# A change to a kernel

A Trainium2 kernel in Tile for eight cores. Each change is traced through the code before it is run; then its result is given, and at the end why.

## The inputs

From the reference program:

~~~python
D_MODEL = 1024
BATCH = 1
SEQ = 256
DEPTH = 2
GRID_W = 64
CTX_LEN = 256
N_Q_HEADS = 8
N_KV_HEADS = 2
HEAD_DIM = 128
ATTN_WIDTH = N_Q_HEADS * HEAD_DIM
KV_WIDTH = N_KV_HEADS * HEAD_DIM
ROPE_AXIS_DIM = HEAD_DIM // 2
ROPE_THETA = 10000.0
Q_BLOCK = 128
SGU_GROUPS = 8
SGU_WIDTH = 512
SGU_CHUNK = 128
FOURIER_GROUPS = 4
FOURIER_WIDTH = 512
N_BRANCHES = 3
FFN_HIDDEN = -(-8 * D_MODEL // (3 * 256)) * 256
Q_END = ATTN_WIDTH
K_END = Q_END + KV_WIDTH
V_END = K_END + KV_WIDTH
SGU_END = V_END + 2 * SGU_WIDTH
FOURIER_END = SGU_END + FOURIER_WIDTH
IN_WIDTH = FOURIER_END + N_BRANCHES * D_MODEL
DEEPNORM_ALPHA = (2 * DEPTH) ** 0.25
DEEPNORM_BETA = (8 * DEPTH) ** -0.25
LN_EPS = 1e-6
RMS_EPS = 1e-6
kernel_name = 'hybrid_gated_attn_gmlp_fourier_dit_block'
_drawn_inputs = setup_float32
def setup_float32(seed: int = 0) -> dict:
    key = jax.random.key(0)
    ks = jax.random.split(key, 24)
    f32 = jnp.float32
    L, D = DEPTH, D_MODEL
    def nrm(k, shape, scale):
        return jax.random.normal(k, shape, f32) * scale
    return {
        'x': nrm(ks[0], (BATCH, SEQ, D), 1.0),
        'c': nrm(ks[1], (BATCH, D), 1.0),
        'ctx': nrm(ks[2], (BATCH, CTX_LEN, D), 1.0),
        'c_ctx': nrm(ks[3], (D,), 1.0),
        'w_ada': nrm(ks[4], (L, D, 6 * D), D ** -0.5),
        'b_ada': nrm(ks[5], (L, 6 * D), 0.01),
        'w_in': nrm(ks[6], (L, D, IN_WIDTH), D ** -0.5),
        'q_gain': 1.0 + nrm(ks[7], (L, HEAD_DIM), 0.02),
        'k_gain': 1.0 + nrm(ks[8], (L, HEAD_DIM), 0.02),
        'sgu_ln_g': 1.0 + nrm(ks[9], (L, SGU_WIDTH), 0.02),
        'sgu_ln_b': nrm(ks[10], (L, SGU_WIDTH), 0.02),
        'w_spatial': nrm(ks[11], (L, SGU_GROUPS, SGU_CHUNK, SGU_CHUNK), SGU_CHUNK ** -0.5),
        'b_spatial': 1.0 + nrm(ks[12], (L, SGU_GROUPS, SGU_CHUNK), 0.02),
        'w_br_attn': nrm(ks[13], (L, ATTN_WIDTH, D), ATTN_WIDTH ** -0.5),
        'w_br_sgu': nrm(ks[14], (L, SGU_WIDTH, D), SGU_WIDTH ** -0.5),
        'w_br_fourier': nrm(ks[15], (L, FOURIER_WIDTH, D), FOURIER_WIDTH ** -0.5),
        'w_out': nrm(ks[16], (L, D, D), D ** -0.5 * DEEPNORM_BETA),
        'ln1_g': 1.0 + nrm(ks[17], (L, D), 0.02),
        'ln1_b': nrm(ks[18], (L, D), 0.02),
        'w_up': nrm(ks[19], (L, D, 2 * FFN_HIDDEN), D ** -0.5),
        'w_down': nrm(ks[20], (L, FFN_HIDDEN, D), FFN_HIDDEN ** -0.5 * DEEPNORM_BETA),
        'ln2_g': 1.0 + nrm(ks[21], (L, D), 0.02),
        'ln2_b': nrm(ks[22], (L, D), 0.02),
    }
def setup_float32(seed=0):
    import zlib
    import numpy as np
    out = dict(_drawn_inputs(seed))
    spreads = {}
    factors = {'ctx': 5.416,
     'b_ada': 5.879,
     'q_gain': 22.561,
     'k_gain': 23.517,
     'sgu_ln_g': 23.731,
     'sgu_ln_b': 25.307,
     'b_spatial': 25.374}
    for name, (base, spread) in spreads.items():
        noise = np.random.default_rng([zlib.crc32(name.encode()), seed]).standard_normal(out[name].shape)
        drawn = base * np.exp(spread * noise) if base else spread * noise
        out[name] = __import__('jax').numpy.asarray(drawn.astype(out[name].dtype))
    for name, factor in factors.items():
        out[name] = (out[name] * factor).astype(out[name].dtype)
    return out
def setup_inputs():
    return {k: jnp.asarray(v).astype(jnp.bfloat16) for k, v in setup_float32(0).items()}
~~~

## The kernel

This version passes the check below. Parts that the changes do not touch are left out, as marked.

~~~python
import math
import ml_dtypes
import numpy as np
import concourse.bass as bass
from concourse import mybir
from concourse.kernels.custom_comms.mesh import tile_mesh_allgather_device, tile_mesh_alltoall_device
G8 = [list(range(8))]
ALL = ("core_a", "core_b", "hbm")
BF = mybir.dt.bfloat16
F32 = mybir.dt.float32
I32 = mybir.dt.int32
ACT = mybir.ActivationFunctionType
OP = mybir.AluOpType
AX = mybir.AxisListType
ALPHA = 4.0 ** 0.25
HID = 352
# ... lines 17 to 32 left out
def _tables():
# ... lines 34 to 42 left out
    rope = cs.reshape(2, 128, 2, 128).transpose(1, 0, 2, 3)
    a = 2 * np.pi * np.outer(np.arange(128), np.arange(128)) / 128
    chan = np.concatenate([np.cos(a), -np.sin(a)], axis=1) / np.sqrt(128.0)
    b = 2 * np.pi * np.outer(t, t) / 256
    tok = np.stack([np.cos(b), np.sin(b)], axis=1) / np.sqrt(256.0)
    tok = tok.reshape(2, 128, 2, 2, 128).transpose(3, 1, 0, 2, 4)
    return rope, chan, tok
class Stream:
    pass
def kernel(tc, ins, outs):
    nc = tc.nc
    out = outs[0]
# ... lines 55 to 68 stand in the diff
        cst = es.enter_context(tc.tile_pool(name="cst", bufs=1))
        wk = es.enter_context(tc.tile_pool(name="wk", bufs=2))
        w1 = es.enter_context(tc.tile_pool(name="w1", bufs=1))
        pz = es.enter_context(tc.tile_pool(name="pz", bufs=1, space=bass.MemoryType.PSUM))
# ... lines 73 to 83 left out
        mm = PE.matmul
        hist = []
        depth = [4]
        def wdma(dst, src):
            d = nc.sync.dma_start(out=dst, in_=src)
            if len(hist) >= depth[0]:
                tc.add_manual_dep(d.ins, hist[-depth[0]].ins.name, mybir.DependencyInfo(mybir.DependencyClass.Sync, mybir.DependencyReason.DATA), reason="pace")
            hist.append(d)
            return d
        def adma(dst, src):
            return nc.scalar.dma_start(out=dst, in_=src)
        def sdma(dst, src):
            return nc.sync.dma_start(out=dst, in_=src)
        def load(shape, src, name, dt=BF, how=wdma, pool=None, tag=None):
            t = (pool or cst).tile(shape, dt, name=name, tag=tag or name)
            how(t[:], src)
            return t
        w_in = ins["w_in"]
        Ws = [Stream(), Stream()]
        def blk(l, dst, off, n, pieces=2):
            src = w_in[l, :, bass.ds(off, n)].rearrange("(k p) f -> p k f", p=128)
# ... lines 105 to 123 left out
        def load_g(l):
            Ws[l].g = []
            for b in range(3):
                t = cst.tile([128, 8, 128], BF, name=f"wg{l}{b}")
                blk(l, t[:], pid * 128 + 3072 + 1024 * b, 128)
                Ws[l].g.append(t)
        def load_br(l):
            W = Ws[l]
            W.brf = load([128, 4, 128], ins["w_br_fourier"][l].rearrange("(k p) f -> p k f", p=128), f"wbrf{l}")
            W.brs = cst.tile([128, 8, 128], BF, name=f"wbrs{l}")
            for h in range(2):
                wdma(W.brs[64 * h:64 * h + 64], ins["w_br_sgu"][l].rearrange("(k p) f -> p k f", p=64))
            W.bra = cst.tile([128, 8, 128], BF, name=f"wbra{l}")
            src = ins["w_br_attn"][l].rearrange("(k p) f -> p k f", p=128)
# ... lines 138 to 140 left out
        def load_up(l):
            W = Ws[l]
            W.up = [cst.tile([128, 8, HID], BF, name=f"wup{l}{h}") for h in range(2)]
# ... lines 144 to 146 left out
        def load_down(l):
            W = Ws[l]
            W.down = cst.tile([128, 3, 1024], BF, name=f"wdown{l}")
            src = ins["w_down"][l, 0:256, :].rearrange("(k p) f -> p k f", p=128)
            wdma(W.down[:, 0, :], src[:, 0])
            wdma(W.down[:, 1, :], src[:, 1])
            wdma(W.down[0:96, 2, :], ins["w_down"][l, 256:352, :])
        def load_ada(l, c0, n, name, **k):
            t = (k.pop("pool", None) or cst).tile([128, n], BF, name=name, tag=k["tag"])
            for i in range(0, n, 1024):
                wdma(t[:, i:i + 1024], ins["w_ada"][l, :, c0 + i:c0 + i + 1024])
            return t
# ... lines 159 to 167 stand in the diff
        sdma(cc[:, 0:1], ins["c"].rearrange("o p -> p o"))
        sdma(cc[:, 1:2], ins["c_ctx"].rearrange("(p o) -> p o", o=1))
        xraw = w1.tile([128, 2, 1024], BF, name="xraw", tag="aallx")
        for n in range(2):
# ... lines 172 to 210 stand in the diff
        MAGIC = float(0x5F3759DF)
        def rsqrt(dst, var, eps, n, tag):
            xe = wk.tile([128, n], F32, name="rs_xe", tag=tag + "xe")
            V.tensor_scalar(out=xe[:], in0=var, scalar1=eps, scalar2=None, op0=OP.add)
            y = wk.tile([128, n], F32, name="rs_y", tag=tag + "y")
            V.tensor_scalar(out=y[:].bitcast(I32), in0=xe[:].bitcast(I32), scalar1=-0.5, scalar2=MAGIC, op0=OP.mult, op1=OP.add)
            t = wk.tile([128, n], F32, name="rs_t", tag=tag + "t")
            for it in range(2):
                V.tensor_tensor(out=t[:], in0=y[:], in1=y[:], op=OP.mult)
                V.scalar_tensor_tensor(out=t[:], in0=t[:], scalar=-0.5, in1=xe[:], op0=OP.mult, op1=OP.mult)
                V.scalar_tensor_tensor(out=dst if it == 1 else y[:], in0=t[:], scalar=1.5, in1=y[:], op0=OP.add, op1=OP.mult)
# ... lines 222 to 228 stand in the diff
        X.raw, C.raw = xraw, craw
        def ln_pre_stats(s):
            st = cst.tile([128, 2, 2, 6], F32, name=f"st{s.n}")
            s.ag = cst.tile([128, 2, 2], F32, name=f"ag{s.n}")
            s.rs = cst.tile([128, 2], F32, name=f"rs0{s.n}")
            for n in range(2):
                for h in range(2):
                    V.bn_stats(out=st[:, n, h, :], in_=s.raw[:, n, 512 * h:512 * h + 512])
            for n in range(2):
                V.bn_aggr(out=s.ag[:, n, :], in_=st[:, n, :, :].rearrange("p a b -> p (a b)"))
            rsqrt(s.rs[:], s.ag[:, :, 1], 1e-6, 2, "r2")
        def ln_pre_stats_act(s):
            s.ag = cst.tile([128, 2, 2], F32, name=f"ag{s.n}")
            s.rs = cst.tile([128, 2], F32, name=f"rs0{s.n}")
            sm = cst.tile([128, 2, 2], F32, name=f"sm0{s.n}")
            jk = w1.tile([128, 1024], BF, name="jk", tag="sndc")
# ... lines 245 to 269 stand in the diff
        def own_state():
            for s in (X, C):
# ... lines 272 to 278 stand in the diff
            V.tensor_copy(dst[:], tp[:])
        mod = [cst.tile([128, 48, 2], F32, name=f"mod{l}") for l in range(2)]
        mpend = []
        def mod_mm(l, wt, b0, b1):
            n = (b1 - b0) * 2
            ps = bank("modps")
            for b in range(b0, b1):
                mm(ps[:, 2 * (b - b0):2 * (b - b0) + 2], lhsT=wt[:, (b - b0) * 128:(b - b0 + 1) * 128], rhs=sil[:], start=True, stop=True)
            snd = w1.tile([128, n], F32, name="mods", tag="mods")
            S.copy(out=snd[:], in_=ps[:, :n])
            rcv = w1.tile([128, 8, n], F32, name="modr", tag="modr")
            tile_mesh_allgather_device(tc, rcv[:], snd[:], "R p f -> S p R f", replica_groups=G8, stream="m")
            mpend.append((l, b0, b1, rcv))
        def mod_fin():
            l, b0, b1, rcv = mpend.pop(0)
            m = mod[l][:, b0:b1, :].rearrange("p b c -> p (b c)")
            V.tensor_reduce(out=m, in_=rcv[:].rearrange("p r f -> p f r"), axis=AX.X, op=OP.add)
            V.tensor_tensor(out=mod[l][:, b0:b1, :], in0=mod[l][:, b0:b1, :],
                            in1=bada[:, l * 48 + b0:l * 48 + b1].unsqueeze(2).to_broadcast([128, b1 - b0, 2]), op=OP.add)
            for v in range(6):
                lo, hi = v * 8, v * 8 + 8
                if lo >= b0 and hi <= b1:
                    if v in (1, 4):
                        V.tensor_scalar(out=mod[l][:, lo:hi, :], in0=mod[l][:, lo:hi, :], scalar1=1.0, scalar2=None, op0=OP.add)
                    elif v in (2, 5):
# ... lines 304 to 328 stand in the diff
            q = L[l]
# ... lines 330 to 363 stand in the diff
                s.zv, s.zk = z[:, :, 0:128], z[:, :, 128:256]
        def sumsq(ss, z, j):
            sq = wk.tile([128, 128], BF, name="sq", tag="sqj")
            for n in range(2):
                S.activation(out=sq[:], in_=z[:, n, :], func=ACT.Square, scale=128.0 ** -0.5, accum_out=ss[:, j, n:n + 1])
        def k_out(s, l, qk, rr):
            q = L[l]
# ... lines 371 to 377 stand in the diff
            S.copy(out=L[l].v[:, 2 * s.i:2 * s.i + 2, :], in_=s.zv)
# ... lines 379 to 385 stand in the diff
            s.rq = w1.tile([128, 2], F32, name="rq", tag="rq" + s.n)
# ... lines 387 to 396 stand in the diff
            t1 = w1.tile([128, 2, 256], F32, name="t1", tag="t1")
            t2 = w1.tile([128, 2, 256], F32, name="t2", tag="t2")
            zin = s.z[:, :, 128:384]
            cg, sg = (t[:].rearrange("p n a d -> p n (a d)") for t in (q.cg, q.sg))
            V.tensor_tensor(out=t1[:], in0=zin, in1=cg, op=OP.mult)
# ... lines 402 to 412 stand in the diff
            rr = w1.tile([128, 2], F32, name="rr1", tag="rr1")
            z = s.zq if a else s.zk
            sumsq(ss, z, 0)
            qk = w1.tile([128, 2, 2, 128], BF, name="qk", tag="qk")
            V.tensor_tensor(out=qk[:, :, a], in0=z, in1=K.gains[l][:, a:a + 1].to_broadcast([128, 2, 128]), op=OP.mult)
            if a:
                q_out(s, qk)
            rsqrt(rr[:], ss[:, 0], 1e-6, 2, "rk")
            if a:
                q_scale(s, rr[:])
# ... lines 423 to 438 stand in the diff
            tile_mesh_allgather_device(tc, s.vall[:].rearrange("p r a b -> p r (a b)"), s.vst[:].rearrange("p a b -> p (a b)"), "R p f -> S p R f", replica_groups=G8, stream=s.n)
        def fourier_a(s, l):
            W = Ws[l]
# ... lines 442 to 448 stand in the diff
            s.fT = wk.tile([128, 256], BF, name="fT", tag="fT")
            S.copy(out=s.fT[:], in_=ps[:, 0:256])
        def fourier_c(s, l):
            fT = s.fT
# ... lines 453 to 471 stand in the diff
            V.tensor_tensor(out=vn[:], in0=vn[:], in1=q.sln[:, 0:1, :].to_broadcast([128, 2, 64]), op=OP.mult)
            vb = w1.tile([128, 2, 64], BF, name="vb", tag="vb")
            V.tensor_tensor(out=vb[:], in0=vn[:], in1=q.sln[:, 1:2, :].to_broadcast([128, 2, 64]), op=OP.add)
            ps = bank("mixps")
            mm(ps[:, 0:128], lhsT=q.wspT[:], rhs=vb[:].rearrange("p n f -> p (n f)"), start=True, stop=True)
# ... lines 477 to 484 stand in the diff
            q = L[l]
            s.k0, s.nk = (0, 512) if s.i == 0 else (256, 256)
            nk = s.nk
            s.sc = zbank("sps")
            for n in range(2):
                mm(s.sc[:, n, 0:nk], lhsT=s.qT[:, 128 * n:128 * n + 128], rhs=q.kT[:, s.k0:s.k0 + nk], start=True, stop=True)
            mx = wk.tile([128, 2], F32, name="mx", tag="mx")
            nb = wk.tile([128, 2], F32, name="nb", tag="nb")
            s.pe = w1.tile([128, 2, 512], BF, name="pexp", tag="pexp")
            s.sm = wk.tile([128, 2], F32, name="sm", tag="sm")
            for n in range(2):
                V.tensor_reduce(out=mx[:, n:n + 1], in_=s.sc[:, n, 0:nk], axis=AX.X, op=OP.max)
                V.scalar_tensor_tensor(out=nb[:, n:n + 1], in0=mx[:, n:n + 1], scalar=-1.0, in1=s.rq[:, n:n + 1], op0=OP.mult, op1=OP.mult)
                S.activation(out=s.pe[:, n, 0:nk], in_=s.sc[:, n, 0:nk], func=ACT.Exp, bias=nb[:, n:n + 1], scale=s.rq[:, n:n + 1], accum_out=s.sm[:, n:n + 1])
        def att_p(s, l):
            q = L[l]
            nk, nt = s.nk, s.nk // 128
            pT = w1.tile([128, 4, 256], BF, name="pT", tag="pT")
# ... lines 503 to 512 stand in the diff
            a = w1.tile([128, 256], BF, name="aT", tag="aT" + s.n)
# ... lines 514 to 526 stand in the diff
            pfa = bank("mf")
            s.pfa = pfa
            for j in range(4):
                mm(pfa[:, 0:256], lhsT=W.brf[:, j, :], rhs=s.gfall[:, 2 * j:2 * j + 2, 128:256], start=(j == 0), stop=(j == 3))
# ... lines 531 to 535 left out
            m2 = wk.tile([128, 256], BF, name="m2", tag="m2")
# ... lines 537 to 541 left out
        def merge_b(s, l):
            W = Ws[l]
# ... lines 544 to 549 left out
        def scatter(s, lhs_tiles, rhs_tiles):
            snd = w1.tile([128, 8, 256], BF, name="snd", tag="snd" + s.n)
            nk = len(lhs_tiles)
            for n in range(2):
                for h in range(2):
                    ps = bank("dps")
# ... lines 556 to 562 left out
            s.rcv = w1.tile([128, 8, 256], BF, name="rcv", tag="rcv" + s.n)
            tile_mesh_alltoall_device(tc, s.rcv[:], snd[:], "R (S i) m f -> S (m i) R f", replica_groups=G8, stream=s.n)
        epsr = cst.tile([128, 2], F32, name="epsr")
        P.memset(epsr[:, 0:1], 0.0)
        P.memset(epsr[:, 1:2], 256e-6)
        def ln_stats(s, y, st):
            c = 4 * s.i
# ... lines 570 to 609 stand in the diff
            l2, v2 = (l, 3) if v == 2 else (l + 1, 0)
            shift, scale = mv(l2, v2, s.i), mv(l2, v2 + 1, s.i)
            tp = tbank("xn_t", [128, 2, 128])
            hh = w1.tile([128, 32, 8], BF, name="hh", tag="hh" + s.n)
# ... lines 614 to 628 stand in the diff
            for i, (o, w) in enumerate(KH):
# ... lines 630 to 636 stand in the diff
                V.tensor_tensor(out=hid[0:w, i, :], in0=ps[0:w, 256:512], in1=t[0:w], op=OP.mult)
            scatter(s, [hid[0:w, i, :] for i, (o, w) in enumerate(KH)], [W.down[0:w, i, :] for i, (o, w) in enumerate(KH)])
        sil = cst.tile([128, 2], BF, name="sil")
        silt = cst.tile([128, 2], F32, name="silt")
# ... lines 641 to 688 stand in the diff
        load_f(1)
        load_g(1)
        load_br(1)
        load_up(1)
        load_down(1)
# ... lines 694 to 700 stand in the diff
        mod_mm(1, ada1a, 0, 16)
        mod_mm(1, ada1b, 16, 48)
        mod_fin()
        mod_fin()
        ln_update(X, 0, 5)
        ffn(C, 0)
        layer_consts(1)
# ... lines 708 to 721 stand in the diff
        c_qk(1, 0)
        att_s(X, 1)
        merge_a(X, 1)
        att_p(X, 1)
        merge_b(X, 1)
        ln_update(X, 1, 2)
        ffn(X, 1)
        fin = ln_update(X, 1, 5, last=True)
# ... lines 730 to 735 left out
~~~

## The check

Each version is built for the chip and then run in the instruction-level simulator with its race detector on. The run must end, and the outputs must be finite and agree with the reference within bounds. A version can fail by a data race, a semaphore race, a deadlock, NaN or inf, wrong values, a read of memory that it has not written, or a refusal by the build. The simulator fills memory that was never written with NaN and refuses most reads of bytes that still belong to an earlier tile. Tile gives a tile its slot at its first write; tiles of one tag take their slots in the order in which the code first writes them, while other ready work may be reordered; a deadlock over slots is found when the kernel is built.

## Change 1, to the kernel above

~~~diff
--- before.py
+++ after.py
@@ -55,14 +55,14 @@
     V, S, P, PE = nc.vector, nc.scalar, nc.gpsimd, nc.tensor
     rope_np, chan_np, tok_np = _tables()
     bf = ml_dtypes.bfloat16
-    rope_d = nc.inline_tensor(np.ascontiguousarray(rope_np).astype(np.float32), name="rope_t")
-    chan_d = nc.inline_tensor(np.ascontiguousarray(chan_np).astype(bf), name="chan_t")
-    tok_d = nc.inline_tensor(np.ascontiguousarray(tok_np).astype(bf), name="tok_t")
-    id_d = nc.inline_tensor(np.eye(128).astype(bf), name="ident_b")
-    idf_d = nc.inline_tensor(np.eye(128).astype(np.float32), name="ident_f")
     j = np.arange(128)
     tokid = (j // 64) * 16 + j % 16
-    blk_d = nc.inline_tensor(np.ascontiguousarray((tokid[:, None] == tokid[None, :]) / 1024.0).astype(np.float32), name="blk_f")
+    blk_np = (tokid[:, None] == tokid[None, :]) / 1024.0
+    f32_np = np.concatenate([rope_np.reshape(128, 512), np.eye(128), blk_np], axis=1)
+    b16_np = np.concatenate([np.eye(128), chan_np], axis=1)
+    f32_d = nc.inline_tensor(np.ascontiguousarray(f32_np).astype(np.float32), name="f32_t")
+    b16_d = nc.inline_tensor(np.ascontiguousarray(b16_np).astype(bf), name="b16_t")
+    tok_d = nc.inline_tensor(np.ascontiguousarray(tok_np).astype(bf), name="tok_t")
     pid = nc.sync.partition_id()
     from contextlib import ExitStack
     with ExitStack() as es:
@@ -159,9 +159,7 @@
         def own_load(i, n):
             t = cst.tile([128, 256], BF, name=f"own{i}")
             src = ins[n][0, bass.ds(pid * 32, 32), :].rearrange("(i n) (q f) -> n q i f", n=2, q=4)
-            for m in range(2):
-                for q in range(4):
-                    sdma(t[64 * m + 16 * q:64 * m + 16 * q + 16, :], src[m, q])
+            sdma(t[:], src)
             return t
         K = Stream()
         cc = cst.tile([128, 2], BF, name="cc")
@@ -172,39 +170,41 @@
             sdma(xraw[:, n], ins["x"][0, 128 * n:128 * n + 128, :])
         ada0a = w1.tile([128, 2048], BF, name="ada0a", tag="rcvx")
         sdma(ada0a[:], ins["w_ada"][0, :, 0:2048])
-        ident = load([128, 128], id_d[:], "ident", how=adma)
+        b16 = load([128, 384], b16_d[:], "b16", how=adma)
+        ident, K.chan = b16[:, 0:128], b16[:, 128:384]
         brow = load([96, 128], ins["b_ada"].rearrange("l (k p) -> (l k) p", p=128), "brow", how=adma)
-        K.rope = load([128, 2, 2, 128], rope_d[:], "rope", F32, how=adma)
-        K.gains, K.sgw = [], []
-        for l in range(2):
-            t = cst.tile([128, 2, 128], BF, name=f"gain{l}")
-            for i, n in enumerate(["k_gain", "q_gain"]):
-                adma(t[:, i, :], ins[n][l:l + 1, :].to_broadcast([128, 128]))
-            K.gains.append(t)
-        for l in range(2):
-            t = cst.tile([128, 2, 64], BF, name=f"sglnrow{l}")
-            for i, n in enumerate(["sgu_ln_g", "sgu_ln_b"]):
-                adma(t[:, i, :], ins[n][l:l + 1, :].to_broadcast([128, 64]))
-            wsp = load([128, 128], ins["w_spatial"][l, 0], f"wsp{l}", how=adma)
-            bsp = load([128, 1], ins["b_spatial"][l].rearrange("o p -> p o"), f"bsp{l}", how=adma)
-            K.sgw.append((t, wsp, bsp))
+        f32t = load([128, 768], f32_d[:], "f32t", F32, how=adma)
+        K.rope = f32t[:, 0:512].rearrange("p (n e d) -> p n e d", n=2, e=2)
+        K.identf, K.blk = f32t[:, 512:640], f32t[:, 640:768]
+        gains = cst.tile([128, 2, 2, 128], BF, name="gains")
+        for i, n in enumerate(["k_gain", "q_gain"]):
+            adma(gains[:, :, i, :], ins[n][:, :].unsqueeze(0).to_broadcast([128, 2, 128]))
+        K.gains = [gains[:, 0], gains[:, 1]]
         craw = cst.tile([128, 2, 1024], BF, name="craw", tag="slot0")
         for n in range(2):
             wdma(craw[:, n], ins["ctx"][0, 128 * n:128 * n + 128, :])
         load_tok(0, "vkqus", 1)
         load_f(0)
-        K.chan = load([128, 256], chan_d[:], "chan", how=sdma)
+        sgln = cst.tile([128, 2, 2, 64], BF, name="sgln")
+        for i, n in enumerate(["sgu_ln_g", "sgu_ln_b"]):
+            sdma(sgln[:, :, i, :], ins[n][:, :].unsqueeze(0).to_broadcast([128, 2, 64]))
+        wsp = load([128, 2, 128], ins["w_spatial"].rearrange("l o p f -> p (l o) f"), "wsp", how=sdma)
+        bsp = cst.tile([128, 2], BF, name="bsp")
+        for l in range(2):
+            sdma(bsp[:, l:l + 1], ins["b_spatial"][l].rearrange("o p -> p o"))
+        K.sgw = [(sgln[:, l], wsp[:, l], bsp[:, l:l + 1]) for l in range(2)]
+        load_g(0)
         K.tokc = cst.tile([128, 2, 2, 128], BF, name="tokc")
         sdma(K.tokc[:], tok_d[bass.ds(pid % 2, 1)].rearrange("o p a b c -> p (o a) b c"))
-        load_g(0)
         ada0b = load_ada(0, 2048, 4096, "ada0b", tag="slot1")
-        K.identf = load([128, 128], idf_d[:], "identf", F32, how=sdma)
-        K.blk = load([128, 128], blk_d[:], "blkm", F32, how=sdma)
-        K.lnrow = cst.tile([64, 128], BF, name="lnrow")
-        for i, n in enumerate(["ln1_g", "ln1_b", "ln2_g", "ln2_b"]):
-            sdma(K.lnrow[16 * i:16 * i + 16], ins[n].rearrange("l (k p) -> (l k) p", p=128))
         depth[0] = 3
         load_br(0)
+        lnr = cst.tile([128, 2, 4, 256], BF, name="lnr")
+        for i, n in enumerate(["ln1_g", "ln1_b", "ln2_g", "ln2_b"]):
+            for l in range(2):
+                src = ins[n][l].rearrange("(q f) -> q f", q=4).unsqueeze(1).to_broadcast([4, 16, 256])
+                for m in range(2):
+                    sdma(lnr[64 * m:64 * m + 64, l, i, :], src)
         K.own = [own_load(0, "x"), own_load(1, "ctx")]
         load_up(0)
         load_down(0)
@@ -222,7 +222,7 @@
         stp = pst.tile([128, 512], F32, name="stp")
         def warm(n):
             for _ in range(n):
-                mm(stp[:, 128:512], lhsT=ident[:], rhs=ident[:].unsqueeze(1).to_broadcast([128, 3, 128]), start=True, stop=True)
+                mm(stp[:, 128:512], lhsT=ident, rhs=ident.unsqueeze(1).to_broadcast([128, 3, 128]), start=True, stop=True)
         X, C = Stream(), Stream()
         X.i, C.i = 0, 1
         X.n, C.n = "x", "c"
@@ -245,25 +245,34 @@
             for n in range(2):
                 S.activation(out=jk[:], in_=s.raw[:, n, :], func=ACT.Identity, scale=1.0 / 1024, accum_out=sm[:, 0, n:n + 1])
                 S.activation(out=jk[:], in_=s.raw[:, n, :], func=ACT.Square, scale=1.0 / 32, accum_out=sm[:, 1, n:n + 1])
-            V.tensor_copy(s.ag[:, :, 0], sm[:, 0, :])
-            V.tensor_tensor(out=s.ag[:, :, 1], in0=sm[:, 0, :], in1=sm[:, 0, :], op=OP.mult)
-            V.tensor_tensor(out=s.ag[:, :, 1], in0=sm[:, 1, :], in1=s.ag[:, :, 1], op=OP.subtract)
-            rsqrt(s.rs[:], s.ag[:, :, 1], 1e-6, 2, "r2")
+            s.sm = sm
+        def ln_pre_pool(s):
+            sm, m2 = s.sm, cst.tile([128, 2], F32, name="m2")
+            mh = cst.tile([128, 2], F32, name="mh")
+            P.memset(mh[:], -0.5)
+            P.tensor_tensor(out=m2[:], in0=sm[:, 0, :], in1=sm[:, 0, :], op=OP.mult)
+            P.tensor_tensor(out=m2[:], in0=sm[:, 1, :], in1=m2[:], op=OP.subtract)
+            P.tensor_scalar(out=m2[:], in0=m2[:], scalar1=1e-6, scalar2=None, op0=OP.add)
+            P.tensor_tensor(out=s.rs[:], in0=m2[:], in1=mh[:], op=OP.pow)
+            s.xn = w1.tile([128, 2, 1024], BF, name="xn", tag="gfall" + s.n)
+            for n in range(2):
+                P.tensor_scalar(out=s.xn[:, n, :], in0=s.raw[:, n, :], scalar1=sm[:, 0, n:n + 1], scalar2=s.rs[:, n:n + 1], op0=OP.subtract, op1=OP.mult)
         def ln_pre_xn(s):
             s.xn = w1.tile([128, 2, 1024], BF, name="xn", tag="gfall" + s.n)
             for n in range(2):
                 V.tensor_scalar(out=s.xn[:, n, :], in0=s.raw[:, n, :], scalar1=s.ag[:, n, 0:1], scalar2=s.rs[:, n:n + 1], op0=OP.subtract, op1=OP.mult)
         def h_first(s):
-            s.h = w1.tile([128, 256, 8], BF, name="h0", tag="hall" + s.n)
+            h0 = w1.tile([128, 2, 256, 4], BF, name="h0", tag="hall" + s.n)
+            s.hk = lambda k, a=0, b=256: h0[:, k // 4, a:b, k % 4]
             for n in range(2):
                 tp = tbank("h_t", [128, 8, 128])
                 for k in range(8):
-                    PE.transpose(tp[:, k, :], s.xn[:, n, k * 128:(k + 1) * 128], ident[:])
-                for k in range(8):
-                    o = s.h[:, 128 * n:128 * n + 128, k]
+                    PE.transpose(tp[:, k, :], s.xn[:, n, k * 128:(k + 1) * 128], ident)
+                for k in (0, 4, 1, 5, 2, 6, 3, 7):
+                    o = h0[:, k // 4, 128 * n:128 * n + 128, k % 4]
                     i = tp[:, k, :]
                     sc, sh = mod[0][:, 8 + k, s.i:s.i + 1], mod[0][:, k, s.i:s.i + 1]
-                    if n:
+                    if k >= 4:
                         S.activation(out=o, in_=i, func=ACT.Identity, bias=sh, scale=sc)
                     else:
                         V.tensor_scalar(out=o, in0=i, scalar1=sc, scalar2=sh, op0=OP.mult, op1=OP.add)
@@ -272,7 +281,6 @@
                 s.x = cst.tile([128, 256], F32, name=f"state{s.n}")
                 S.copy(out=s.x[:], in_=K.own[s.i][:])
         bada = cst.tile([128, 96], F32, name="bada")
-        lnv = cst.tile([128, 64], F32, name="lnv")
         def colvec(dst, rows, n):
             tp = tbank("cv", [128, n])
             PE.transpose(tp[:], rows[:], ident[0:n, 0:n])
@@ -304,25 +312,20 @@
                         V.tensor_scalar(out=mod[l][:, lo:hi, :], in0=mod[l][:, lo:hi, :], scalar1=0.5, scalar2=None, op0=OP.mult)
         def mv(l, v, c):
             return mod[l][:, 8 * v:8 * v + 8, c]
-        def lncol(i, l):
-            return lnv[:, 16 * i + 8 * l:16 * i + 8 * l + 8]
         rows = {}
         def rowvec(key, tag, col):
             e = w1.tile([128, 2, 2, 4, 16], F32, name="rv_e", tag="rv_e")
             for h in range(2):
-                P.tensor_copy(e[:, h], col[:, h::2].unsqueeze(1).unsqueeze(3).to_broadcast([128, 2, 4, 16]))
+                S.copy(out=e[:, h], in_=col[:, h::2].unsqueeze(1).unsqueeze(3).to_broadcast([128, 2, 4, 16]))
             ps = bank("rv_p")
             for h in range(2):
-                PE.transpose(ps[:, 128 * h:128 * h + 128], e[:, h].rearrange("p n q i -> p (n q i)"), K.identf[:])
+                PE.transpose(ps[:, 128 * h:128 * h + 128], e[:, h].rearrange("p n q i -> p (n q i)"), K.identf)
             t = cst.tile([128, 256], F32, name="row" + tag, tag=tag)
             S.copy(out=t[:], in_=ps[:, 0:256])
             rows[key] = t
         def gate_rows(l, v):
             for s in (X, C) if l == 0 else (X,):
                 rowvec((l, s.n, v), f"gr{s.n}{v}", mv(l, v, s.i))
-        def ln_rows(l, which):
-            for i in which:
-                rowvec((l, i), f"lnr{i}", lncol(i, l))
         L = [Stream(), Stream()]
         def layer_consts(l):
             g = K.gains[l]
@@ -330,34 +333,35 @@
             q.cg = cst.tile([128, 2, 2, 128], F32, name=f"cg{l}", tag="cg")
             q.sg = cst.tile([128, 2, 2, 128], F32, name=f"sg{l}", tag="sg")
             for n in range(2):
-                P.tensor_tensor(out=q.cg[:, n], in0=K.rope[:, n, 0:1, :].to_broadcast([128, 2, 128]), in1=g[:], op=OP.mult)
+                P.tensor_tensor(out=q.cg[:, n], in0=K.rope[:, n, 0:1, :].to_broadcast([128, 2, 128]), in1=g, op=OP.mult)
                 for e in range(2):
                     P.tensor_tensor(out=q.sg[:, n, :, e::2], in0=K.rope[:, n, 1:2, e::2].to_broadcast([128, 2, 64]), in1=g[:, :, (1 - e)::2], op=OP.mult)
             t, wsp, bsp = K.sgw[l]
             q.wspT = cst.tile([128, 128], BF, name=f"wspT{l}")
             q.bsp = cst.tile([128, 1], F32, name=f"bspf{l}")
-            P.tensor_scalar(out=q.bsp[:], in0=bsp[:], scalar1=0.5, scalar2=None, op0=OP.mult)
+            P.tensor_scalar(out=q.bsp[:], in0=bsp, scalar1=0.5, scalar2=None, op0=OP.mult)
             q.sln = t
             q.kT = cst.tile([128, 512], BF, name=f"kT{l}")
             q.v = cst.tile([128, 4, 128], BF, name=f"v{l}")
         def wsp_prep(l):
             tp = tbank("wsp_t", [128, 128])
-            PE.transpose(tp[:], K.sgw[l][1][:], ident[:])
+            PE.transpose(tp[:], K.sgw[l][1], ident)
             S.mul(out=L[l].wspT[:], in_=tp[:], mul=0.5)
+        KO = [(0, 4, 1, 5, 2, 6, 3, 7), tuple(range(8))]
         def z_mm(s, l):
             W = Ws[l]
             z = zbank("ztok")
             for n in range(2):
-                for k in range(8):
-                    mm(z[:, n, :], lhsT=s.h[:, 128 * n:128 * n + 128, k], rhs=W.tok[:, k, :], start=(k == 0), stop=(k == 7))
+                for k in KO[l]:
+                    mm(z[:, n, :], lhsT=s.hk(k, 128 * n, 128 * n + 128), rhs=W.tok[:, k, :], start=(k == KO[l][0]), stop=(k == KO[l][7]))
             s.zv, s.zk, s.zq, s.zs = (z[:, :, 128 * i:128 * i + 128] for i in range(4))
             s.z = z
         def z_half(s, l, half):
             W = Ws[l]
             z = bank("zhalf")[:].rearrange("p (n f) -> p n f", n=2)
             for n in range(2):
-                for k in range(8):
-                    mm(z[:, n, :], lhsT=s.h[:, 128 * n:128 * n + 128, k], rhs=W.tok[:, k, 256 * half:256 * half + 256], start=(k == 0), stop=(k == 7))
+                for k in KO[l]:
+                    mm(z[:, n, :], lhsT=s.hk(k, 128 * n, 128 * n + 128), rhs=W.tok[:, k, 256 * half:256 * half + 256], start=(k == KO[l][0]), stop=(k == KO[l][7]))
             if half:
                 s.zq, s.zs = z[:, :, 0:128], z[:, :, 128:256]
             else:
@@ -371,7 +375,7 @@
             tp = tbank("k_t", [128, 2, 128])
             for n in range(2):
                 V.tensor_scalar(out=qk[:, n, 0, :], in0=qk[:, n, 0, :], scalar1=rr[:, n:n + 1], scalar2=None, op0=OP.mult)
-                PE.transpose(tp[:, n, :], qk[:, n, 0, :], ident[:])
+                PE.transpose(tp[:, n, :], qk[:, n, 0, :], ident)
             kc = 256 * s.i
             S.copy(out=q.kT[:, kc:kc + 256], in_=tp[:].rearrange("p n d -> p (n d)"))
         def v_out(s, l):
@@ -379,7 +383,7 @@
         def q_out(s, qk):
             tp = tbank("q_t", [128, 2, 128])
             for n in range(2):
-                PE.transpose(tp[:, n, :], qk[:, n, 1, :], ident[:])
+                PE.transpose(tp[:, n, :], qk[:, n, 1, :], ident)
             s.qT = w1.tile([128, 256], BF, name="qT", tag="qT" + s.n)
             S.copy(out=s.qT[:], in_=tp[:].rearrange("p n d -> p (n d)"))
         def q_scale(s, rr):
@@ -387,10 +391,11 @@
             V.tensor_scalar(out=s.rq[:], in0=rr, scalar1=128.0 ** -0.5, scalar2=None, op0=OP.mult)
         def flat(t):
             return t.rearrange("p a b -> p (a b)")
-        def z_qk(l):
+        def z_qk(l, joint):
             s, q = X, L[l]
-            ss = wk.tile([128, 2, 2], F32, name="ss", tag="ss")
-            rr = w1.tile([128, 2, 2], F32, name="rr", tag="rr")
+            m = 3 if joint else 2
+            ss = wk.tile([128, m, 2], F32, name="ss", tag="ss")
+            rr = w1.tile([128, m, 2], F32, name="rr", tag="rr")
             sumsq(ss, s.zk, 0)
             sumsq(ss, s.zq, 1)
             qk = w1.tile([128, 2, 2, 128], BF, name="qk", tag="qk")
@@ -402,11 +407,22 @@
             for e in range(2):
                 V.tensor_tensor(out=t2[:, :, e::2], in0=zin[:, :, (1 - e)::2], in1=sg[:, :, e::2], op=OP.mult)
             V.tensor_tensor(out=qk[:].rearrange("p n a d -> p n (a d)"), in0=t1[:], in1=t2[:], op=OP.add)
-            rsqrt(flat(rr[:]), flat(ss[:]), 1e-6, 4, "rq")
             q_out(s, qk)
+            if joint:
+                sumsq(ss, C.zk, 2)
+                qkc = w1.tile([128, 2, 1, 128], BF, name="qkc", tag="qkc")
+            sgu_pre_a(s)
+            if joint:
+                V.tensor_tensor(out=qkc[:, :, 0], in0=C.zk, in1=K.gains[l][:, 0:1].to_broadcast([128, 2, 128]), op=OP.mult)
+            rsqrt(flat(rr[:]), flat(ss[:]), 1e-6, 2 * m, f"rq{m}")
             k_out(s, l, qk, rr[:, 0])
+            if joint:
+                k_out(C, l, qkc, rr[:, 2])
             q_scale(s, rr[:, 1])
+            sgu_pre_b(s)
             v_out(s, l)
+            if joint:
+                v_out(C, l)
         def c_qk(l, a):
             s = C
             ss = wk.tile([128, 1, 2], F32, name="ss1", tag="ss1")
@@ -423,16 +439,17 @@
             else:
                 k_out(s, l, qk, rr)
                 v_out(s, l)
-        def sgu_pre(s, l):
+        def sgu_pre_a(s):
             z = s.zs
-            s.vst = w1.tile([128, 2, 6], F32, name="vst", tag="vst" + s.n)
-            a = wk.tile([128, 2, 128], F32, name="ga", tag="ga")
+            a = s.ga = wk.tile([128, 2, 128], F32, name="ga", tag="ga")
             S.activation(out=a[:], in_=z, func=ACT.Square)
             V.tensor_scalar(out=a[:], in0=a[:], scalar1=0.044715, scalar2=1.0, op0=OP.mult, op1=OP.add)
             V.tensor_tensor(out=a[:], in0=z, in1=a[:], op=OP.mult)
             S.activation(out=a[:], in_=a[:], func=ACT.Tanh, scale=math.sqrt(2 / math.pi))
+        def sgu_pre_b(s):
+            s.vst = w1.tile([128, 2, 6], F32, name="vst", tag="vst" + s.n)
             s.uv = w1.tile([128, 2, 128], F32, name="gg", tag=f"gg{s.n}")
-            V.scalar_tensor_tensor(out=s.uv[:], in0=a[:], scalar=1.0, in1=z, op0=OP.add, op1=OP.mult)
+            V.scalar_tensor_tensor(out=s.uv[:], in0=s.ga[:], scalar=1.0, in1=s.zs, op0=OP.add, op1=OP.mult)
             for n in range(2):
                 V.bn_stats(out=s.vst[:, n, :], in_=s.uv[:, n, 64:128])
             s.vall = w1.tile([128, 8, 2, 6], F32, name="vall", tag="vall" + s.n)
@@ -442,7 +459,7 @@
             s.gf = w1.tile([128, 256], BF, name="gf", tag="gf" + s.n)
             ps = bank("fps")
             for k in range(8):
-                mm(ps[:, 0:256], lhsT=W.f[:, k, :], rhs=s.h[:, :, k], start=(k == 0), stop=(k == 7))
+                mm(ps[:, 0:256], lhsT=W.f[:, k, :], rhs=s.hk(k), start=(k == 0), stop=(k == 7))
             s.fps = ps
         def fourier_b(s, l):
             ps = s.fps
@@ -453,19 +470,23 @@
             y = wk.tile([128, 2, 256], BF, name="fy", tag="fy")
             ps2 = bank("fps2")
             for n in range(2):
-                mm(ps2[:, 256 * n:256 * n + 256], lhsT=fT[:, 128 * n:128 * n + 128], rhs=K.chan[:], start=True, stop=True)
+                mm(ps2[:, 256 * n:256 * n + 256], lhsT=fT[:, 128 * n:128 * n + 128], rhs=K.chan, start=True, stop=True)
             S.copy(out=y[:].rearrange("p a b -> p (a b)"), in_=ps2[:])
             ps3 = bank("fps3")
             for i, (n, e) in enumerate([(0, 0), (0, 1), (1, 0), (1, 1)]):
                 mm(ps3[:, 0:128], lhsT=y[:, n, 128 * e:128 * e + 128], rhs=K.tokc[:, n, e, :], start=(i == 0), stop=(i == 3))
             S.copy(out=s.gf[:, 128:256], in_=ps3[:, 0:128])
-        def sgu_post(s, l):
+        def sgu_post_a(s, l):
             q = L[l]
             mvv = wk.tile([128, 2, 2], F32, name="mvv", tag="mvv")
             for n in range(2):
                 V.bn_aggr(out=mvv[:, n, :], in_=s.vall[:, :, n, :])
             rs = wk.tile([128, 2], F32, name="vrs", tag="vrs")
             rsqrt(rs[:], mvv[:, :, 1], 4e-6, 2, "r2")
+            s.mvv, s.vrs = mvv, rs
+        def sgu_post_b(s, l):
+            q = L[l]
+            mvv, rs = s.mvv, s.vrs
             vn = w1.tile([128, 2, 64], F32, name="vn", tag="vn")
             for n in range(2):
                 V.tensor_scalar(out=vn[:, n], in0=s.uv[:, n, 64:128], scalar1=mvv[:, n, 0:1], scalar2=rs[:, n:n + 1], op0=OP.subtract, op1=OP.mult)
@@ -477,8 +498,9 @@
             go = w1.tile([128, 2, 64], BF, name="go", tag="go")
             V.scalar_tensor_tensor(out=go[:], in0=ps[:, 0:128].rearrange("p (n f) -> p n f", n=2), scalar=q.bsp[:], in1=s.uv[:, :, 0:64], op0=OP.add, op1=OP.mult)
             tp = tbank("go_t", [128, 128])
-            PE.transpose(tp[:], go[:].rearrange("p n f -> p (n f)"), ident[:])
+            PE.transpose(tp[:], go[:].rearrange("p n f -> p (n f)"), ident)
             S.copy(out=s.gf[:, 0:128], in_=tp[:])
+        def gf_ag(s):
             s.gfall = w1.tile([128, 8, 256], BF, name="gfall", tag="gfall" + s.n)
             tile_mesh_allgather_device(tc, s.gfall[:], s.gf[:], "R p f -> S p R f", replica_groups=G8, stream=s.n)
         def att_s(s, l):
@@ -503,10 +525,14 @@
             for n in range(2):
                 V.reciprocal(s.sm[:, n:n + 1], s.sm[:, n:n + 1])
                 V.tensor_scalar(out=s.pe[:, n, 0:nk], in0=s.pe[:, n, 0:nk], scalar1=s.sm[:, n:n + 1], scalar2=None, op0=OP.mult)
+            for n in range(2):
                 tp = tbank("p_t", [128, 4, 128])
                 for j in range(nt):
-                    PE.transpose(tp[:, j, :], s.pe[:, n, 128 * j:128 * j + 128], ident[:])
-                (V.tensor_copy if n else S.copy)(out=pT[:, 0:nt, 128 * n:128 * n + 128], in_=tp[:, 0:nt, :])
+                    PE.transpose(tp[:, j, :], s.pe[:, n, 128 * j:128 * j + 128], ident)
+                if n:
+                    V.tensor_copy(pT[:, 0:nt, 128:256], tp[:, 0:nt, :])
+                else:
+                    S.copy(out=pT[:, 0:nt, 0:128], in_=tp[:, 0:nt, :])
             po = bank("ops")
             for j in range(nt):
                 mm(po[:, 0:256], lhsT=q.v[:, s.k0 // 128 + j, :], rhs=pT[:, j, :], start=(j == 0), stop=(j == nt - 1))
@@ -514,13 +540,18 @@
             S.copy(out=a[:], in_=po[:, 0:256])
             s.aall = w1.tile([128, 8, 256], BF, name="aall", tag="aall" + s.n)
             tile_mesh_allgather_device(tc, s.aall[:], a[:], "R p f -> S p R f", replica_groups=G8, stream=s.n)
-        def gates(s, l):
-            W = Ws[l]
+        def gates(s, l, which=(2, 1, 0)):
+            W = Ws[l]
+            if which[0] != 2:
+                return gates_b(s, l, which)
             s.gt = w1.tile([128, 3, 256], BF, name="gt", tag="gt" + s.n)
-            for b in (2, 1, 0):
+            gates_b(s, l, which)
+        def gates_b(s, l, which):
+            W = Ws[l]
+            for b in which:
                 ps = bank("gps")
                 for k in range(8):
-                    mm(ps[:, 0:256], lhsT=W.g[b][:, k, :], rhs=s.h[:, :, k], start=(k == 0), stop=(k == 7))
+                    mm(ps[:, 0:256], lhsT=W.g[b][:, k, :], rhs=s.hk(k), start=(k == 0), stop=(k == 7))
                 S.activation(out=s.gt[:, b, :], in_=ps[:, 0:256], func=ACT.Tanh, scale=0.5)
         def merge_a(s, l):
             W = Ws[l]
@@ -570,40 +601,41 @@
             ps = stp[:, c:c + 2]
             sq = wk.tile([128, 256], F32, name="lnsq", tag="lnsq")
             V.scalar_tensor_tensor(out=sq[:], in0=y, scalar=1.0, in1=y, op0=OP.mult, op1=OP.mult, accum_out=st[:, 1:2])
-            mm(ps, lhsT=K.blk[:], rhs=epsr[:], start=True, stop=False)
-            mm(ps, lhsT=K.blk[:], rhs=st[:], start=False, stop=True)
+            mm(ps, lhsT=K.blk, rhs=epsr[:], start=True, stop=False)
+            mm(ps, lhsT=K.blk, rhs=st[:], start=False, stop=True)
             nv = wk.tile([128, 1], F32, name="nv", tag="nv" + s.n)
             nvh = wk.tile([128, 1], F32, name="nvh", tag="nvh" + s.n)
             yy = wk.tile([128, 1], F32, name="rs_y", tag="rsy" + s.n)
             t = wk.tile([128, 1], F32, name="rs_t", tag="rst" + s.n)
             mu = wk.tile([128, 1], F32, name="mu", tag="mu" + s.n)
             rs = wk.tile([128, 1], F32, name="lrs", tag="lrs" + s.n)
-            V.tensor_copy(mu[:], ps[:, 0:1])
             V.tensor_scalar(out=nv[:], in0=ps[:, 0:1], scalar1=ps[:, 0:1], scalar2=ps[:, 1:2], op0=OP.mult, op1=OP.subtract)
             V.tensor_scalar(out=yy[:].bitcast(I32), in0=nv[:].bitcast(I32), scalar1=-0.5, scalar2=MAGIC - 2.0 ** 30, op0=OP.mult, op1=OP.add)
             V.tensor_scalar(out=nvh[:], in0=nv[:], scalar1=0.5, scalar2=None, op0=OP.mult)
+            V.tensor_copy(mu[:], ps[:, 0:1])
             for it in range(2):
                 V.tensor_scalar(out=t[:], in0=yy[:], scalar1=yy[:], scalar2=nvh[:], op0=OP.mult, op1=OP.mult)
                 V.scalar_tensor_tensor(out=rs[:] if it else yy[:], in0=t[:], scalar=1.5, in1=yy[:], op0=OP.add, op1=OP.mult)
             return mu[:], rs[:]
         def ln_update(s, l, v, last=False):
-            gate, lng, lnb = rows[l, s.n, v], rows[l, v - 2 if v == 2 else 2], rows[l, v - 1 if v == 2 else 3]
+            i = 0 if v == 2 else 2
+            gate, lng, lnb = rows[l, s.n, v], lnr[:, l, i, :], lnr[:, l, i + 1, :]
             sp = bank("sump")
             for r in range(8):
-                mm(sp[:, 0:256], lhsT=ident[:], rhs=s.rcv[:, r, :], start=(r == 0), stop=(r == 7))
+                mm(sp[:, 0:256], lhsT=ident, rhs=s.rcv[:, r, :], start=(r == 0), stop=(r == 7))
             y = w1.tile([128, 256], F32, name="y", tag="y" + s.n)
             t = w1.tile([128, 256], F32, name="yt", tag="yt" + s.n)
             st = wk.tile([128, 2], F32, name="lst", tag="lst" + s.n)
             V.tensor_tensor(out=t[:], in0=sp[:, 0:256], in1=gate[:], op=OP.mult)
             V.scalar_tensor_tensor(out=y[:], in0=s.x[:], scalar=ALPHA, in1=t[:], op0=OP.mult, op1=OP.add, accum_out=st[:, 0:1])
             mu, rs = ln_stats(s, y[:], st)
-            V.scalar_tensor_tensor(out=t[:], in0=y[:], scalar=mu, in1=lng[:], op0=OP.subtract, op1=OP.mult)
+            V.scalar_tensor_tensor(out=t[:], in0=y[:], scalar=mu, in1=lng, op0=OP.subtract, op1=OP.mult)
             if last:
                 fin = w1.tile([128, 256], BF, name="fin", tag="xn2" + s.n)
-                V.scalar_tensor_tensor(out=fin[:], in0=t[:], scalar=rs, in1=lnb[:], op0=OP.mult, op1=OP.add)
+                V.scalar_tensor_tensor(out=fin[:], in0=t[:], scalar=rs, in1=lnb, op0=OP.mult, op1=OP.add)
                 return fin
             st2 = wk.tile([128, 2], F32, name="lst2", tag="lst" + s.n)
-            V.scalar_tensor_tensor(out=s.x[:], in0=t[:], scalar=rs, in1=lnb[:], op0=OP.mult, op1=OP.add, accum_out=st2[:, 0:1])
+            V.scalar_tensor_tensor(out=s.x[:], in0=t[:], scalar=rs, in1=lnb, op0=OP.mult, op1=OP.add, accum_out=st2[:, 0:1])
             mu, rs = ln_stats(s, s.x[:], st2)
             xn = w1.tile([128, 256], BF, name="xn2", tag="xn2" + s.n)
             V.tensor_scalar(out=xn[:], in0=s.x[:], scalar1=mu, scalar2=rs, op0=OP.subtract, op1=OP.mult)
@@ -614,15 +646,16 @@
             hv = hh[:].rearrange("p (i n) (q h) -> p h n q i", n=2, h=2)
             hm = w1.tile([128, 2, 2, 4, 16], F32, name="hm", tag="yt" + s.n)
             for h in range(2):
-                PE.transpose(tp[:, h, :], xn[:, 128 * h:128 * h + 128], ident[:])
+                PE.transpose(tp[:, h, :], xn[:, 128 * h:128 * h + 128], ident)
             for h in range(2):
                 sc = scale[:, h::2].unsqueeze(1).unsqueeze(3).to_broadcast([128, 2, 4, 16])
                 V.tensor_tensor(out=hm[:, h], in0=tp[:, h, :].rearrange("p (n q i) -> p n q i", n=2, q=4), in1=sc, op=OP.mult)
             for h in range(2):
                 sh = shift[:, h::2].unsqueeze(1).unsqueeze(3).to_broadcast([128, 2, 4, 16])
                 V.tensor_tensor(out=hv[:, h], in0=hm[:, h], in1=sh, op=OP.add)
-            s.h = w1.tile([128, 256, 8], BF, name="hall", tag="hall" + s.n)
-            tile_mesh_allgather_device(tc, s.h[:].rearrange("p (r t) k -> p r (t k)", r=8), hh[:].rearrange("p t k -> p (t k)"), "R p f -> S p R f", replica_groups=G8, stream=s.n)
+            hall = w1.tile([128, 256, 8], BF, name="hall", tag="hall" + s.n)
+            s.hk = lambda k, a=0, b=256: hall[:, a:b, k]
+            tile_mesh_allgather_device(tc, hall[:].rearrange("p (r t) k -> p r (t k)", r=8), hh[:].rearrange("p t k -> p (t k)"), "R p f -> S p R f", replica_groups=G8, stream=s.n)
         def ffn(s, l):
             W = Ws[l]
             hid = w1.tile([128, 3, 256], BF, name="hid", tag="hid" + s.n)
@@ -630,7 +663,7 @@
                 ps = bank("ups")
                 for h in range(2):
                     for k in range(8):
-                        mm(ps[0:w, 256 * h:256 * h + 256], lhsT=W.up[h][:, k, o:o + w], rhs=s.h[:, :, k], start=(k == 0), stop=(k == 7))
+                        mm(ps[0:w, 256 * h:256 * h + 256], lhsT=W.up[h][:, k, o:o + w], rhs=s.hk(k), start=(k == 0), stop=(k == 7))
                 t = wk.tile([128, 256], F32, name="ft", tag="ft")
                 S.activation(out=t[0:w], in_=ps[0:w, 0:256], func=ACT.Tanh, scale=0.5)
                 V.scalar_tensor_tensor(out=t[0:w], in0=t[0:w], scalar=1.0, in1=ps[0:w, 0:256], op0=OP.add, op1=OP.mult)
@@ -641,48 +674,51 @@
         S.activation(out=silt[:], in_=cc[:], func=ACT.Tanh, scale=0.5)
         V.tensor_scalar(out=silt[:], in0=silt[:], scalar1=0.5, scalar2=0.5, op0=OP.mult, op1=OP.add)
         V.tensor_tensor(out=sil[:], in0=silt[:], in1=cc[:], op=OP.mult)
+        warm(14)
         colvec(bada, brow, 96)
-        warm(8)
         ln_pre_stats(X)
         ln_pre_xn(X)
         mod_mm(0, ada0a, 0, 16)
+        warm(12)
+        ln_pre_stats_act(C)
         layer_consts(0)
-        ln_pre_stats_act(C)
-        ln_pre_xn(C)
+        ln_pre_pool(C)
         mod_fin()
         h_first(X)
         z_mm(X, 0)
         h_first(C)
         z_half(C, 0, 0)
         fourier_a(X, 0)
-        z_qk(0)
-        sgu_pre(X, 0)
-        c_qk(0, 0)
+        z_qk(0, True)
+        wsp_prep(0)
+        fourier_b(X, 0)
         att_s(X, 0)
-        fourier_b(X, 0)
+        sgu_post_a(X, 0)
+        gates(X, 0, (2, 1))
+        att_p(X, 0)
+        sgu_post_b(X, 0)
         fourier_c(X, 0)
-        wsp_prep(0)
-        att_p(X, 0)
+        gf_ag(X)
+        gates(X, 0, (0,))
         z_half(C, 0, 1)
-        sgu_post(X, 0)
-        gates(X, 0)
         mod_mm(0, ada0b, 16, 48)
         c_qk(0, 1)
-        sgu_pre(C, 0)
+        sgu_pre_a(C)
+        sgu_pre_b(C)
         fourier_a(C, 0)
         fourier_b(C, 0)
         fourier_c(C, 0)
-        colvec(lnv, K.lnrow, 64)
         own_state()
         merge_a(X, 0)
         merge_b(X, 0)
         mod_fin()
-        ln_rows(0, (0, 1))
         gate_rows(0, 2)
         att_s(C, 0)
+        sgu_post_a(C, 0)
         gates(C, 0)
-        sgu_post(C, 0)
         att_p(C, 0)
+        sgu_post_b(C, 0)
+        gf_ag(C)
         ada1a = load_ada(1, 0, 2048, "ada1a", tag="slot0")
         ada1b = load_ada(1, 2048, 4096, "ada1b", tag="slot1")
         load_tok(1, "vkqus")
@@ -694,7 +730,6 @@
         ln_update(X, 0, 2)
         merge_a(C, 0)
         merge_b(C, 0)
-        ln_rows(0, (2, 3))
         gate_rows(0, 5)
         ffn(X, 0)
         ln_update(C, 0, 2)
@@ -708,14 +743,14 @@
         wsp_prep(1)
         z_mm(X, 1)
         fourier_a(X, 1)
-        z_qk(1)
-        sgu_pre(X, 1)
+        z_qk(1, False)
         fourier_b(X, 1)
         fourier_c(X, 1)
+        gates(X, 1)
+        sgu_post_a(X, 1)
+        sgu_post_b(X, 1)
+        gf_ag(X)
         ln_update(C, 0, 5)
-        gates(X, 1)
-        sgu_post(X, 1)
-        ln_rows(1, range(4))
         gate_rows(1, 2)
         gate_rows(1, 5)
         z_half(C, 1, 0)
~~~

### Trace

**Step 1. Inventory, in diff order.**
- Constants: `f32_d` packs rope, identity and block matrix (768 columns). `b16_d` packs identity and chan (384).
- `own_load`: eight DMAs become one.
- Loads: `b16`, `f32t`, `gains`, `sgln`, `wsp`, `bsp` are merged tiles. `lnr` [128,2,4,256] BF replaces `lnrow`/`lnv`. `load_g(0)` moves up.
- `warm`: `ident` is now a view.
- - `ln_pre_pool`: C's variance, its rsqrt and `xn` (tag `gfallc`) move to GpSimd.
- `h_first`: tile [128,2,256,4], accessor `s.hk`, V/S split by k.
- `rowvec`: copies move from P to S. `ln_rows` is gone.
- `z_mm`/`z_half`: order `KO`.
- `z_qk(l, joint)`: takes C's k and v; new tags `qkc`, `rq2`, `rq3`.
- `sgu_pre` and `sgu_post` split; `gf_ag` is separate; `att_p` has two loops; `gates` takes `which`.
- `ln_stats`: `mu` copy later. `ln_update`: `lnr` views, `hall` with `hk`.
- Main sequence reordered in both layers.

**Step 2. Packed constants.** `rope_np.reshape(128, 512)` flattens [128,2,2,128] row-major, and `rearrange("p (n e d) -> p n e d", n=2, e=2)` undoes it over columns 0 to 511. Identity sits at 512:640, block at 640:768, matching the slices. In `b16`, identity is 0:128 and chan, [cos, -sin] of 256 columns, is 128:384. The printed uses drop `[:]` consistently, and `ident[0:n, 0:n]` slices a view. Each view has its load as writer.

**Step 3. Does the single `own_load` DMA map the same bytes?** The source `"(i n) (q f) -> n q i f"` has steps n 1024, q 256, i 2048, f 1. Old partition: 64m+16q+i. Flattening n,q,i gives 64n+16q+i, so first (0), middle (n=0,q=3,i=5: 53) and last (127) agree. The source is four-dimensional, the destination two. Because q spans 4·256 = 1024, exactly the n step, (n q) folds to eight of step 256, leaving [8,16,256]. Both sides hold 32768 elements, and the destination's partition stays in dim 0. The printed code does not show whether the builder demands equal shapes; a residual doubt.

**Step 4. `lnr`.** Source [4,16,256] with a zero step on the middle dim, destination [64,256] at 64m. Partition 64m+16q+i gets features 256q..256q+255. The old `rowvec` gave partition (n,q,i), column 128h+f, feature 128(2q+h)+f = 256q+128h+f: the same value. A repeated source is allowed by the Trainium skill's DMA page; only repeated destinations are dangerous, and each element is written once. Index: v=2 reads 0,1 (ln1), v=5 reads 2,3 (ln2). All 16 slices (2 l, 4 i, 2 m) are written before the first `ln_update` in program order. BF16 inputs lose nothing here.

**Step 5. Gains and SGU rows.** `ins[n][:, :].unsqueeze(0).to_broadcast([128, 2, 128])` matches `gains[:, :, i, :]`; `gains[:, l]` is [128,2,128], as before. `sgln` is alike with 64. `w_spatial` as "p (l o) f" with o=1 gives two layers. `bsp[:, l:l+1]` is [128,1].

**Step 6. GpSimd statistics.** `sm[:,0]` is the mean and `sm[:,1]` is E[x²], from scales 1/1024 and (1/32)². `m2` becomes variance plus 1e-6, then `pow` with `mh` = -0.5 gives the rsqrt; `mh` is written by the memset. All operands are in SBUF, so the ban on GpSimd in PSUM is respected. Each core works on its own partitions, and Tile adds the waits. The Trainium skill does not say whether GpSimd takes `pow`; nothing printed refuses it. C's `s.ag` is now never written, but nothing reads it: `ln_pre_xn(C)` is gone.

**Step 7. `hk` layout.** k=0 → [0,·,0], k=5 → [1,·,1], k=7 → [1,·,3]; each (k,n) is written once over 128 tokens. `W.tok[:, k, :]` uses the same k. With `KO[0]`, start is at k=0 and stop at k=7; with `KO[1]`, likewise. One group finishes before the next starts in its bank, so the bit clearing by the second start does no harm. V and S read the same `h_t` bank alternately; could they collide? Tile serializes same-bank pairs from two engines, which costs time only.

**Step 8. `z_qk(0, True)`.** m=3: `ss` rows 0,1,2 are filled by `sumsq` with n=0,1, so all six columns exist before `rsqrt(..., 6)`. `k_out(C, l, qkc, rr[:, 2])` reads `qkc[:, n, 0, :]`, written just before; columns 256:512 of `kT` follow. `v_out(C)` fills v slots 2,3. C's key has no rope in `c_qk` either. `ga` precedes `sgu_pre_b`, which has one PSUM tensor input, `s.zs`. At layer 1, `joint` is False and `c_qk(1, 0)` still precedes `att_s(X, 1)`.

**Step 9. PSUM and slot order.** `zbank("sps")` in `att_s(X, 0)` needs the `ztok` readers done: `sgu_pre_b` and `v_out(s)` both come earlier inside `z_qk`. C's `zhalf` is read last by `v_out(C)`, before the next `bank` tile, `gps`. `fps` is copied out in `fourier_b` before `gates`. The helper definitions are left out, but no printed tile waits on a reader that comes behind the tile needing its slot. In `att_p` both scalings precede both transposes; each `p_t` is drained in its trip.

**Step 10. `gf`, `gt` and streams.** Layer 0 X: `sgu_post_b` writes columns 0:128, `fourier_c` 128:256, then `gf_ag`. Layer 1 X and C write both halves before `gf_ag` too. `gates(X,0,(2,1))` makes `gt`; `(0,)` fills the rest before `merge_a`. `mvv`/`vrs` have two buffers and at most one live pair. Collectives on stream x run vall, aall, gf on every core in the same order. `hallx` is rewritten only after `gates` and `fourier_a`.

**Step 11. `rowvec` on S.** The input is [128,2,4,16] with broadcasts, three free dims, in SBUF. `rv_e` is freed by the PE transposes, whose PSUM tile needs earlier work only, so no cycle forms.

**Step 12. Space.** `lnr` takes 4096 bytes, equal to four removed 1024-byte rows. `lnv` and `lnrow` free 512, as `qkc` takes 512. The `rq2`/`rq3` and `m2`/`mh` slots are small. The total cannot be formed.

**Step 13. Weighing.** No ordering or value fault was found. Remaining doubts are the unequal DMA shapes and `pow` on GpSimd, both build matters. The riskiest new access is `sdma(t[:], src)`; (n q) of its source folds, and its unequal shapes stay a doubt. The forecast is that the version should pass, with a build refusal the likeliest alternative.

Verdict before the run: it passes the check (chance of passing: 80 in 100).

### Result

The version passed the check.

## Why change 1 passed

A near version read memory that it had not written, or went out of bounds:

~~~text
concourse.bass_interp.WorkerFailure: Worker process crashed during simulation: 4 (exit code 1), 5 (exit code 1), 6 (exit code 1), 7 (exit code 1)
Worker 4 raised RuntimeError: Attempt to read data for sbuf tensor wspT0_320 (id: 54) accessed memory that's uninitialized
(The other workers' errors are in this exception's `raised`, and on stderr.)
~~~

From that version to this one:

~~~diff
--- before.py
+++ after.py
@@ -691,4 +691,5 @@
         fourier_a(X, 0)
         z_qk(0, True)
+        wsp_prep(0)
         fourier_b(X, 0)
         att_s(X, 0)
@@ -698,5 +699,4 @@
         sgu_post_b(X, 0)
         fourier_c(X, 0)
-        wsp_prep(0)
         gf_ag(X)
         gates(X, 0, (0,))
~~~

The weak point is `wspT0`. `layer_consts(0)` only allocates it with `q.wspT = cst.tile(...)`. Its one printed writer is `S.mul(out=L[l].wspT[:], in_=tp[:], mul=0.5)` in `wsp_prep`, and its one printed reader is `lhsT=q.wspT[:]` of the `mixps` matmul, now in `sgu_post_b`.

Change 1 moves both sides. The order `att_s`, `gates(X, 0, (2, 1))`, `att_p`, `sgu_post_b(X, 0)`, `fourier_c(X, 0)` is new, and `wsp_prep(0)` now stands right after `z_qk(0, True)`, ahead of `sgu_post_b(X, 0)`.

In the near version `wsp_prep(0)` stood after `fourier_c(X, 0)`, so the matmul was issued with no earlier writer, and Tile had no write for it to depend on. The message names `wspT0` as uninitialized; the instruction is not named, but that matmul is the only printed reader. The hunks differ in nothing but the place of that call.

The rule comes from the code and the message: a dependency reaches only a write that the program issues before the read. The original kernel was protected by `wsp_prep(0)` ahead of `sgu_post(X, 0)`. In layer 1, `wsp_prep(1)` precedes `z_mm(X, 1)`.

The trace in hindsight. The forecast was right, but no step decided it: `wsp_prep` and `wspT` are absent from the trace, even from steps 9 and 10, which walk the new order.

Step 9, "before the next `bank` tile, `gps`", is false: `ps = bank("fps")` in `fourier_a(X, 0)` comes between `z_half(C, 0, 0)` and `v_out(C)`. Step 10, "run vall, aall, gf", holds for layer 0 only; in layer 1 `gf_ag(X)` precedes `att_p(X, 1)`.

Steps 9 and 11 lean on bank helpers that are left out. The pass settles for build and simulator the unequal DMA shapes of step 3 and `pow` on GpSimd of step 6; a chip is not run.

To carry over. When a helper is split and its calls reordered, list for each half every constant tile it reads and check that the call writing that tile stands earlier in the issued sequence.
